# A change to a kernel

A Trainium2 kernel in Tile. Each change is traced through the code before it is run; then its result is given, and at the end why.

## The inputs

From the reference program:

~~~python
D_MODEL = 2048
BATCH = 1
SEQ = 256
DEPTH = 2
HEAD_DIM = 128
CHUNK = 128
QB = 128
N_A_GROUPS = 8
A_WIDTH = N_A_GROUPS * HEAD_DIM
N_B_HEADS = 8
DILATED_CONFIGS = ((128, 1), (512, 4), (2048, 16))
N_B_GROUPS = len(DILATED_CONFIGS)
B_WIDTH = N_B_HEADS * HEAD_DIM
MIX_WIDTH = A_WIDTH + B_WIDTH
IN_WIDTH = 2 * A_WIDTH + N_B_GROUPS * B_WIDTH + 2 * B_WIDTH
D_FF = -(-8 * D_MODEL // (3 * 256)) * 256
ROPE_THETA = 10000.0
EPS = 1e-6
kernel_name = "hybrid_gmlp_dilated_attn_block"
_drawn_inputs = setup_inputs
def setup_inputs(seed: int = 0) -> dict:
    key = jax.random.key(seed)
    ks = jax.random.split(key, 17)
    f32 = jnp.float32
    nrm = lambda k, shape, scale: jax.random.normal(k, shape, f32) * scale
    gain = lambda k, shape: 1.0 + 0.02 * jax.random.normal(k, shape, f32)
    return {
        "x": jax.random.normal(ks[0], (BATCH, SEQ, D_MODEL), f32),
        "mix_norm": gain(ks[1], (DEPTH, D_MODEL)),
        "w_in": nrm(ks[2], (DEPTH, D_MODEL, IN_WIDTH), D_MODEL ** -0.5),
        "a_ln_g": gain(ks[3], (DEPTH, N_A_GROUPS, HEAD_DIM)),
        "a_ln_b": nrm(ks[4], (DEPTH, N_A_GROUPS, HEAD_DIM), 0.02),
        "a_w_s": nrm(ks[5], (DEPTH, N_A_GROUPS, CHUNK, CHUNK), CHUNK ** -0.5),
        "a_b_s": gain(ks[6], (DEPTH, N_A_GROUPS, CHUNK)),
        "q_norm": gain(ks[7], (DEPTH, HEAD_DIM)),
        "k_norm": gain(ks[8], (DEPTH, HEAD_DIM)),
        "a_out_norm": gain(ks[9], (DEPTH, A_WIDTH)),
        "b_out_norm": gain(ks[10], (DEPTH, B_WIDTH)),
        "w_out": nrm(ks[11], (DEPTH, MIX_WIDTH, D_MODEL), MIX_WIDTH ** -0.5),
        "ffn_norm": gain(ks[12], (DEPTH, D_MODEL)),
        "w_gate": nrm(ks[13], (DEPTH, D_MODEL, D_FF), D_MODEL ** -0.5),
        "w_up": nrm(ks[14], (DEPTH, D_MODEL, D_FF), D_MODEL ** -0.5),
        "w_down": nrm(ks[15], (DEPTH, D_FF, D_MODEL), D_FF ** -0.5),
    }
def setup_inputs(seed=0):
    import zlib
    import numpy as np
    out = dict(_drawn_inputs(seed))
    spreads = {}
    factors = {'a_ln_g': 7.763,
     'a_ln_b': 7.719,
     'a_b_s': 4.954,
     'q_norm': 5.402,
     'k_norm': 5.722,
     'a_out_norm': 3.857,
     'b_out_norm': 3.748,
     'ffn_norm': 3.88}
    for name, (base, spread) in spreads.items():
        noise = np.random.default_rng([zlib.crc32(name.encode()), seed]).standard_normal(out[name].shape)
        drawn = base * np.exp(spread * noise) if base else spread * noise
        out[name] = __import__('jax').numpy.asarray(drawn.astype(out[name].dtype))
    for name, factor in factors.items():
        out[name] = (out[name] * factor).astype(out[name].dtype)
    return out
~~~

## The kernel

This version passes the check below. Lines that stand in the diff are not repeated here, as marked.

~~~python
from contextlib import ExitStack
import concourse.bass as bass
import concourse.tile as tile
from concourse import mybir
from concourse._compat import with_exitstack
from concourse.masks import make_identity
F32 = mybir.dt.float32
F32R = mybir.dt.float32r
BF16 = mybir.dt.bfloat16
ACTF = mybir.ActivationFunctionType
ALU = mybir.AluOpType
P = 128
D = 2048
SEQ = 256
NT = SEQ // P
DEPTH = 2
KD = D // P
NG = 8
NH = 8
HH = 4
W = 512
D_FF = 5632
NFF = D_FF // W
KFF = D_FF // P
A_WIDTH = 1024
DIL = ((128, 1), (512, 4), (2048, 16))
NQ = len(DIL)
EPS = 1e-6
BIG = 1e30
KC = 2
RAW_BUFS = 5
W_BUFS = 4
# ... lines 33 to 38 stand in the diff
        self.kts = kts
        self.operand = operand
        self.done = done
@with_exitstack
# ... lines 43 to 48 stand in the diff
    w_p = ctx.enter_context(tc.tile_pool(name="w_p", bufs=W_BUFS))
    tmp = ctx.enter_context(tc.tile_pool(name="tmp", bufs=5))
    st_p = ctx.enter_context(tc.tile_pool(name="st_p", bufs=32))
    mm_p = ctx.enter_context(tc.tile_pool(name="mm_p", bufs=4, space=PSUM))
    sc_p = ctx.enter_context(tc.tile_pool(name="sc_p", bufs=1, space=PSUM))
    sd_p = ctx.enter_context(tc.tile_pool(name="sd_p", bufs=2, space=PSUM))
    def slot(shape, dtype, name):
        return gen.tile(shape, dtype, tag="g", name=name)
    def t2(name, shape=(P, W), dtype=F32):
        return tmp.tile(list(shape), dtype, tag="t2", name=name)
    def stat(name, shape):
        return st_p.tile(list(shape), F32, tag="st", name=name)
    def side(name, shape=(P, 2, SEQ)):
        return sd_p.tile(list(shape), F32, tag="sd", name=name)
    ident = const.tile([P, P], F32, name="ident")
    mhalf = const.tile([P, 16], F32, name="mhalf")
    junk = const.tile([P, W], BF16, name="junk")
    masks = const.tile([P, NQ, P + SEQ], BF16, name="masks")
    cs = const.tile([P, 2, NT, P], F32, name="cs")
    mixg = const.tile([P, DEPTH, KD], F32, name="mixg")
    ffng = const.tile([P, DEPTH, KD], F32, name="ffng")
    aog = const.tile([P, DEPTH, NG], F32, name="aog")
    bog = const.tile([P, DEPTH, NH], F32, name="bog")
# ... lines 72 to 123 stand in the diff
    layers = [Layer() for _ in range(DEPTH)]
    for l, L in enumerate(layers):
        L.l = l
        L.xT = {}
        L.fT = {}
        L.aT = {}
# ... lines 130 to 136 stand in the diff
            hi, lo = table[kt // 4]
            sl = slice(t * P, (t + 1) * P)
            return hi[:, kt % 4, sl], lo[:, kt % 4, sl]
        return get
# ... lines 141 to 246 stand in the diff
                lambda t: b_out[:, t, :], lambda hi, lo: L.bT.__setitem__(half, (hi, lo)),
                lambda k: bog[:, L.l, half * HH + k:half * HH + k + 1], "bT")
        return job
    def attn_unit(L, half, h, t, left):
# ... lines 251 to 350 stand in the diff
                lambda k: aog[:, L.l, blk * HH + k:blk * HH + k + 1], "aT")
            if blk == 1:
                L.r_a = row_scale(L.ass, 2, 1024, f"ra{L.l}")
        return job
# ... lines 355 to 363 stand in the diff
        if j == D // W - 1:
# ... lines 365 to 377 stand in the diff
                yield from x_columns(
                    j, L.fss, L.fT, lambda k: ffng[:, L.l, k:k + 1], scale_done)
# ... lines 380 to 415 stand in the diff
            yield from x_columns(j, N.xss, N.xT, lambda k: mixg[:, N.l, k:k + 1], scale_done)
        return job
    blocks = []
    for l, L in enumerate(layers):
        L.xss = const.tile([P, NT, 4], F32, name=f"xss{l}")
        L.fss = const.tile([P, NT, 4], F32, name=f"fss{l}")
        L.ass = const.tile([P, NT, 2], F32, name=f"ass{l}")
        L.bss = const.tile([P, NT, 2], F32, name=f"bss{l}")
        kd = list(range(KD))
        order = []
        for half in range(2):
            order.append((10 + half, qk_done(L, half, "k")))
            for g in range(NQ):
                order.append((4 + 2 * g + half, qk_done(L, half, g)))
            order.append((12 + half, v_done(L, half)))
        for blk in range(2):
            order.append((2 + blk, gv_done(L, blk)))
            order.append((blk, gu_done(L, blk)))
        for j, done in order:
            blocks.append(Block(aps["w_in"][l, j], kd, operand(L.xT), done))
        blocks[-len(order)].first = L
        for j, part in ((0, "b"), (1, "b"), (0, "a"), (1, "a"), (2, "b"), (2, "a"), (3, "b"), (3, "a")):
            kts = list(range(8)) if part == "a" else list(range(8, 16))
            tab = operand(L.aT if part == "a" else L.bT)
            blocks.append(Block(
                aps["w_out"][l, j], kts, (lambda kt, t, tab=tab: tab(kt % 8, t)), wout_done(L, j, part)))
        for j in range(NFF):
            blocks.append(Block(aps["w_gate"][l, j], kd, operand(L.fT), gate_done(L, j)))
            blocks.append(Block(aps["w_up"][l, j], kd, operand(L.fT), up_done(L, j)))
        for j in range(D // W):
            blocks.append(Block(aps["w_down"][l, j], list(range(KFF)), operand(L.hT), down_done(L, j)))
    chunks = []
    for b in blocks:
        for i in range(0, len(b.kts), KC):
            chunks.append((b, b.kts[i]))
    raw_t = {}
    split_t = {}
    n_dma = [0]
    n_split = [0]
    def dma_to(i):
        while n_dma[0] <= min(i, len(chunks) - 1):
            b, kt = chunks[n_dma[0]]
            r = raw_p.tile([P, KC, W], F32, tag="raw", name="raw")
            nc.sync.dma_start(out=r, in_=b.src[kt // KC])
            raw_t[n_dma[0]] = r
            n_dma[0] += 1
    def split_to(i):
        while n_split[0] <= min(i, len(chunks) - 1):
            n = n_split[0]
            dma_to(n)
# ... lines 466 to 473 stand in the diff
        nc.sync.dma_start(out=mixg, in_=aps["mix_norm"])
        stage = []
        for j in range(4):
            a = slot([P, 4, SEQ], F32, "xstage")
            nc.sync.dma_start(out=a, in_=aps["xT"][j])
            stage.append(a)
            dma_to(j)
        for j in range(4):
            hi = slot([P, 4, SEQ], F32R, "xTh")
            lo = slot([P, 4, SEQ], F32R, "xTl")
            for k in range(4):
                split_scaled(
# ... lines 486 to 519 stand in the diff
                    split_to(c + SPLIT_AHEAD)
                    dma_to(c + DMA_AHEAD)
                    wh, wl = split_t.pop(c)
                    c += 1
                k = n % KC
                for t in range(NT):
                    hi, lo = b.operand(kt, t)
                    nc.tensor.matmul(out=Z[t], lhsT=hi, rhs=wh[:, k, :], start=n == 0, stop=False)
# ... lines 528 to 539 stand in the diff
    a = a.reshape(l, k // (P * KC), KC, P, n // W, W)
    return np.ascontiguousarray(a.transpose(0, 4, 1, 3, 2, 5))
def _constants():
    import ml_dtypes
    import numpy as np
    f = np.float32
    pos = np.arange(SEQ, dtype=f)
    inv = f(1.0) / (f(10000.0) ** (np.arange(0, P, 2, dtype=f) / f(P)))
    ang = (pos[:, None] * inv[None, :]).astype(f)
    cos, sin = np.cos(ang).astype(f), np.sin(ang).astype(f)
    cs = np.stack([np.concatenate([cos, cos], 1), np.concatenate([-sin, sin], 1)])
    cs = np.ascontiguousarray(cs.reshape(2, NT, P, P).transpose(2, 0, 1, 3))
    d = np.arange(SEQ)[:, None] - np.arange(SEQ)[None, :]
    m = np.stack([(d >= 0) & (d % r == 0) & (d <= w) for w, r in DIL], 1)
    m = np.where(m, f(0), f(BIG))
    m = np.concatenate([m[:P, :, :P], m[P:, :, :]], 2)
    return cs, m.astype(ml_dtypes.bfloat16)
def kernel(**inputs):
    import numpy as np
    import concourse.bacc as bacc
    from concourse.bass_utils import run_bass_kernel_spmd
    a = {k: np.asarray(v) for k, v in inputs.items()}
    x = a["x"].reshape(SEQ, D)
    def per_row(g):
        return np.ascontiguousarray(g.reshape(DEPTH, -1, P).transpose(2, 0, 1))
    def with_swap(g):
        h = P // 2
        return np.ascontiguousarray(
            np.stack([g, np.concatenate([g[:, h:], g[:, :h]], 1)], 1)).reshape(DEPTH, 2 * P)
    cs, masks = _constants()
    arrays = {
        "x": np.ascontiguousarray(x),
        "xT": np.ascontiguousarray(x.T.reshape(4, 4, P, SEQ).transpose(0, 2, 1, 3)),
        "mix_norm": per_row(a["mix_norm"]),
        "ffn_norm": per_row(a["ffn_norm"]),
        "a_out_norm": per_row(a["a_out_norm"]),
        "b_out_norm": per_row(a["b_out_norm"]),
        "a_b_s": per_row(a["a_b_s"]),
        "a_ln_g": a["a_ln_g"].reshape(DEPTH, A_WIDTH),
        "a_ln_b": a["a_ln_b"].reshape(DEPTH, A_WIDTH),
        "a_w_s": np.ascontiguousarray(a["a_w_s"].transpose(0, 3, 1, 2)),
        "q_norm": with_swap(a["q_norm"]),
        "k_norm": with_swap(a["k_norm"]),
        "w_in": _lay_w(a["w_in"]),
        "w_out": _lay_w(a["w_out"]),
        "w_gate": _lay_w(a["w_gate"]),
        "w_up": _lay_w(a["w_up"]),
        "w_down": _lay_w(a["w_down"]),
        "cs": cs,
        "masks": masks,
    }
    nc = bacc.Bacc("TRN2", target_bir_lowering=False, num_devices=1)
    aps, feed = {}, {}
    for name, arr in arrays.items():
        feed[f"in_{name}"] = arr
        aps[name] = nc.dram_tensor(
            f"in_{name}", arr.shape, mybir.dt.from_np(arr.dtype), kind="ExternalInput").ap()
    aps["out"] = nc.dram_tensor("out_0", (SEQ, D), F32, kind="ExternalOutput").ap()
    with tile.TileContext(nc) as tc:
        trunk_kernel(tc, aps)
    res = run_bass_kernel_spmd(nc, [feed], core_ids=[0])
    return res.results[0]["out_0"].reshape(1, SEQ, D)
~~~

## The check

Each version is built for the chip and then run in the instruction-level simulator with its race detector on. The run must end, and the outputs must be finite and agree with the reference within bounds. A version can fail by a data race, a semaphore race, a deadlock, NaN or inf, wrong values, a read of memory that it has not written, or a refusal by the build. The simulator fills memory that was never written with NaN and refuses most reads of bytes that still belong to an earlier tile. Tile gives a tile its slot at its first write; tiles of one tag take their slots in the order in which the code first writes them, while other ready work may be reordered; a deadlock over slots is found when the kernel is built. The race detector takes semaphore waits and drains, with what follows from them, as order. Queue order serves between TensorE's matmuls and transposes, except in the row-tile case below; on another engine it does not order a compute instruction's write after an earlier compute instruction's read, whatever the distance. It also counts as data races, when nothing orders them, two engines on one PSUM bank and 32-partition quadrant, reads included; two matmuls from different row tiles of one tiling mode into one bank and quadrant; and two Pool instructions in which different Q7 cores both read or both write the same 16 partitions, the cores being counted from each operand's start partition. A wait on an engine's compute instruction covers its earlier compute instructions. Most reads of SBUF or PSUM bytes last written under another tensor's name are refused, padding included.

## Change 1, to the kernel above

~~~diff
--- before.py
+++ after.py
@@ -33,6 +33,57 @@
 SPLIT_AHEAD = 3
 DMA_AHEAD = SPLIT_AHEAD + RAW_BUFS - 1
 GEN_BUFS = 30
+MM_NS = 214
+MARGIN_NS = 250
+BACKLOG_NS = 2500
+UNITS = 3
+DBG = True
+class Queues:
+    def __init__(self):
+        self.pe = 0.0
+        self.at = {"act": 0.0, "dve": 0.0, "pool": 0.0}
+        self.chain = 0.0
+    def spend(self, engine, ns):
+        start = max(self.at[engine], self.chain, self.pe)
+        self.at[engine] = start + ns
+        self.chain = start + ns + 90
+    def spend_pe(self, ns):
+        self.pe = max(self.pe, self.chain) + ns
+        self.chain = self.pe + 90
+    def backlog(self):
+        return max(self.at["act"], self.at["dve"]) - self.pe
+class Engine:
+    def __init__(self, queues, engine, name, cost):
+        self._q, self._e, self._name, self._cost = queues, engine, name, cost
+    def __getattr__(self, op):
+        f = getattr(self._e, op)
+        def call(**kw):
+            n = 1
+            for d in kw["out"].shape[1:]:
+                n *= d
+            self._q.spend(self._name, self._cost(op, n, kw))
+            return f(**kw)
+        return call
+def act_cost(op, n, kw):
+    return 90 + 0.84 * n + (0 if isinstance(kw.get("scale", 1.0), float) else 90)
+def dve_cost(op, n, kw):
+    if op == "bn_stats":
+        n = 128
+    return 70 + n * (0.52 if op == "tensor_scalar" else 1.05)
+def pool_cost(op, n, kw):
+    return 1000
+class Lease:
+    def __init__(self, q, n):
+        self.q, self.free = q, [0.0] * n
+    def can(self, n):
+        return sum(f <= self.q.pe for f in self.free) >= n
+    def take(self, n=1):
+        if not self.can(n):
+            yield lambda: self.can(n)
+        self.free.sort()
+        del self.free[:n]
+    def give(self, n=1):
+        self.free += [self.q.chain] * n
 class Block:
     def __init__(self, src, kts, operand, done):
         self.src = src
@@ -43,6 +94,15 @@
 def trunk_kernel(ctx: ExitStack, tc: tile.TileContext, aps: dict):
     nc = tc.nc
     PSUM = bass.MemoryType.PSUM
+    q = Queues()
+    act = Engine(q, nc.scalar, "act", act_cost)
+    dve = Engine(q, nc.vector, "dve", dve_cost)
+    pool = Engine(q, nc.gpsimd, "pool", pool_cost)
+    t2_lease = Lease(q, 5)
+    sd_lease = Lease(q, 2)
+    sc_lease = Lease(q, 1)
+    unit_lease = Lease(q, UNITS)
+    mm_lease = Lease(q, 2)
     const = ctx.enter_context(tc.tile_pool(name="const", bufs=1))
     gen = ctx.enter_context(tc.tile_pool(name="gen", bufs=GEN_BUFS))
     raw_p = ctx.enter_context(tc.tile_pool(name="raw_p", bufs=RAW_BUFS))
@@ -72,52 +132,79 @@
     bs = const.tile([P, DEPTH, NG], F32, name="bs")
     xs = [const.tile([P, D], F32, name=f"xs{t}") for t in range(NT)]
     def rsqrt(out, in_, scale, n):
-        s = stat("rsq", [P, n])
-        nc.vector.tensor_scalar(out=s, in0=in_, scalar1=scale, scalar2=EPS, op0=ALU.mult, op1=ALU.add)
-        nc.gpsimd.tensor_tensor(out=out, in0=s, in1=mhalf[:, :n], op=ALU.pow)
+        flat = 1
+        for d in n:
+            flat *= d
+        s = stat("rsq", [P, *n])
+        e = mhalf[:, :flat]
+        if len(n) == 2:
+            e = e.rearrange("p (a b) -> p a b", a=n[0])
+        dve.tensor_scalar(out=s, in0=in_, scalar1=scale, scalar2=EPS, op0=ALU.mult, op1=ALU.add)
+        pool.tensor_tensor(out=out, in0=s, in1=e, op=ALU.pow)
+    def pause(ns):
+        q.chain = max(q.chain, q.pe) + ns
+        yield
+    class Job:
+        def __init__(self, steps):
+            self.steps = steps
+            self.t = q.pe
+            self.when = None
+        def step(self):
+            saved, q.chain = q.chain, self.t
+            try:
+                self.when = next(self.steps)
+            except StopIteration:
+                jobs.remove(self)
+            self.t, q.chain = q.chain, saved
     jobs = []
-    now = [0]
-    def add(gen_):
-        jobs.append([now[0] + 1, gen_])
-    def run_jobs():
+    def add(steps):
+        jobs.append(Job(steps))
+    def run_jobs(limit=BACKLOG_NS):
         for job in list(jobs):
-            if job[0] <= now[0]:
-                try:
-                    job[0] = now[0] + (next(job[1]) or 1)
-                except StopIteration:
-                    jobs.remove(job)
+            if job.t + MARGIN_NS <= q.pe and (job.when is None or job.when()):
+                if q.backlog() <= limit:
+                    job.step()
     def drain(ready):
+        stuck = 0
         while not ready():
-            assert jobs, "operand is never made"
-            now[0] += 1
-            run_jobs()
+            assert stuck < 2000, "operand is never made"
+            stuck += 1
+            q.pe += 100
+            if DBG: print("drain", round(q.pe), q.at, len(jobs), [(round(j.t), j.steps.__name__, j.steps.gi_frame.f_lineno) for j in jobs][:3])
+            run_jobs(1e9)
     def split_scaled(hi, lo, src, g):
-        nc.scalar.activation(out=hi, in_=src, func=ACTF.Copy, scale=g)
-        nc.vector.scalar_tensor_tensor(
+        act.activation(out=hi, in_=src, func=ACTF.Copy, scale=g)
+        dve.scalar_tensor_tensor(
             out=lo, in0=src, scalar=g, in1=hi.bitcast(F32), op0=ALU.mult, op1=ALU.subtract)
     def transpose_pair(src_of, c0, name):
         tp = side(name)
         for i in range(2):
             for t in range(NT):
+                q.spend_pe(108)
                 nc.tensor.transpose(
                     out=tp[:, i, t * P:(t + 1) * P], in_=src_of(t)[:, (c0 + i) * P:(c0 + i + 1) * P],
                     identity=ident)
         return tp
-    def quad_T(src_of, put, g_of, name, delay=2):
+    def quad_T(src_of, put, g_of, name):
+        yield from sd_lease.take(2)
         hi = slot([P, 4, SEQ], F32R, name + "h")
         lo = slot([P, 4, SEQ], F32R, name + "l")
+        tps = [transpose_pair(src_of, 2 * pr, name + "p") for pr in range(2)]
+        yield
         for pr in range(2):
-            tp = transpose_pair(src_of, 2 * pr, name + "p")
-            yield 1
+            tp = tps[pr]
             if g_of is None:
                 sl = slice(2 * pr, 2 * pr + 2)
-                nc.scalar.activation(out=hi[:, sl, :], in_=tp, func=ACTF.Copy)
-                nc.vector.tensor_tensor(
+                act.activation(out=hi[:, sl, :], in_=tp, func=ACTF.Copy)
+                dve.tensor_tensor(
                     out=lo[:, sl, :], in0=tp, in1=hi[:, sl, :].bitcast(F32), op=ALU.subtract)
             else:
                 for i in range(2):
                     k = 2 * pr + i
                     split_scaled(hi[:, k, :], lo[:, k, :], tp[:, i, :], g_of(k))
+            sd_lease.give()
+            if pr == 0:
+                yield
         put(hi, lo)
     class Layer:
         pass
@@ -130,7 +217,8 @@
         L.bT = {}
         L.hT = {}
         L.kv = {}
-        L.attn_done = 0
+        L.s = {}
+        L.tab_ready = False
     def operand(table):
         def get(kt, t):
             drain(lambda: kt // 4 in table)
@@ -141,106 +229,119 @@
     def row_scale(ssq, n, width, name):
         r = const.tile([P, NT], F32, name=name)
         s = stat("rs", [P, NT])
-        nc.vector.tensor_reduce(out=s, in_=ssq, axis=mybir.AxisListType.X, op=ALU.add)
-        rsqrt(r, s, 1.0 / width, NT)
+        dve.tensor_reduce(out=s, in_=ssq, axis=mybir.AxisListType.X, op=ALU.add)
+        rsqrt(r, s, 1.0 / width, (NT,))
         return r
     def layer_consts(L):
         l = L.l
-        yield 7
+        yield from pause(9000)
+        yield from t2_lease.take(2)
         L.tab = slot([P, 4, NT, P], F32, "tab")
-        for i, nm in enumerate(("q_norm", "k_norm")):
-            g = t2("gn", (P, 2, P))
-            nc.sync.dma_start(out=g, in_=aps[nm][l].partition_broadcast(P))
-            yield 2
+        g = [t2("gn", (P, 2, P)) for _ in range(2)]
+        for i, nm in enumerate(("k_norm", "q_norm")):
+            nc.sync.dma_start(out=g[i], in_=aps[nm][l].partition_broadcast(P))
+        yield from pause(6000)
+        for i in range(2):
             for j in range(2):
                 for t in range(NT):
-                    nc.vector.scalar_tensor_tensor(
+                    dve.scalar_tensor_tensor(
                         out=L.tab[:, 2 * i + j, t, :], in0=cs[:, j, t, :],
-                        scalar=-(P ** -0.5) if i == 0 else 1.0, in1=g[:, j, :],
+                        scalar=1.0 if i == 0 else -(P ** -0.5), in1=g[i][:, j, :],
                         op0=ALU.mult, op1=ALU.mult)
-            yield 1
+            t2_lease.give()
+            yield
         L.tab_ready = True
-        yield 2
+        yield from pause(9000)
         L.lng = slot([P, A_WIDTH], F32, "lng")
         L.lnb = slot([P, A_WIDTH], F32, "lnb")
         L.wsT = slot([P, NG, P], F32, "wsT")
         nc.sync.dma_start(out=L.lng, in_=aps["a_ln_g"][l].partition_broadcast(P))
         nc.sync.dma_start(out=L.lnb, in_=aps["a_ln_b"][l].partition_broadcast(P))
         nc.sync.dma_start(out=L.wsT, in_=aps["a_w_s"][l])
-        yield 4
-        nc.gpsimd.affine_select(
+        yield from pause(9000)
+        pool.affine_select(
             out=L.wsT, in_=L.wsT, pattern=[[0, NG], [1, P]], compare_op=ALU.is_ge, fill=0.0,
             base=0, channel_multiplier=-1)
     def qk_done(L, half, which):
         def job(Z):
-            i = 0 if which != "k" else 1
+            i = 0 if which == "k" else 1
+            yield lambda: hasattr(L, "r")
+            ssq = stat("qss", [P, NT, HH])
+            for t in range(NT):
+                for h in range(HH):
+                    act.activation(
+                        out=junk[:, :P], in_=Z[t][:, h * P:(h + 1) * P], func=ACTF.Square,
+                        scale=L.r[:, t:t + 1], accum_out=ssq[:, t, h:h + 1])
+                yield
+            f = stat("qf", [P, NT, HH])
+            rsqrt(f, ssq, 1.0 / P, (NT, HH))
+            yield lambda: L.tab_ready
+            yield from t2_lease.take(4)
+            f2 = stat("qf2", [P, NT, HH])
+            for t in range(NT):
+                dve.tensor_scalar(
+                    out=f2[:, t, :], in0=f[:, t, :], scalar1=L.r[:, t:t + 1], scalar2=None,
+                    op0=ALU.mult)
             ro = []
-            fs = []
-            for t in range(NT):
-                ssq = stat("qss", [P, HH])
-                for h in range(HH):
-                    nc.scalar.activation(
-                        out=junk[:, :P], in_=Z[t][:, h * P:(h + 1) * P], func=ACTF.Square,
-                        scale=L.r[:, t:t + 1], accum_out=ssq[:, h:h + 1])
-                f = stat("qf", [P, HH])
-                rsqrt(f, ssq, 1.0 / P, HH)
-                fs.append(f)
-                yield 1
-            yield 1
-            for t in range(NT):
-                f2 = stat("qf2", [P, HH])
-                nc.vector.tensor_scalar(
-                    out=f2, in0=fs[t], scalar1=L.r[:, t:t + 1], scalar2=None, op0=ALU.mult)
+            pns = []
+            for t in range(NT):
                 pn = t2("pn", (P, HH, P))
-                nc.vector.tensor_tensor(
+                dve.tensor_tensor(
                     out=pn, in0=Z[t].rearrange("p (h d) -> p h d", h=HH),
-                    in1=f2.unsqueeze(2).to_broadcast([P, HH, P]), op=ALU.mult)
+                    in1=f2[:, t, :].unsqueeze(2).to_broadcast([P, HH, P]), op=ALU.mult)
+                pns.append(pn)
+                yield
+            mm_lease.give()
+            for t in range(NT):
+                pn = pns[t]
                 o = t2("ro", (P, HH, P))
-                yield 1
                 A = L.tab[:, 2 * i, t, :]
                 B = L.tab[:, 2 * i + 1, t, :]
                 hf = P // 2
                 for a, b in ((0, hf), (hf, 0)):
-                    nc.vector.tensor_tensor(
+                    dve.tensor_tensor(
                         out=o[:, :, a:a + hf], in0=pn[:, :, b:b + hf],
                         in1=B[:, a:a + hf].unsqueeze(1).to_broadcast([P, HH, hf]), op=ALU.mult)
-                yield 1
-                nc.vector.tensor_tensor(
+                yield
+                dve.tensor_tensor(
                     out=pn, in0=pn, in1=A.unsqueeze(1).to_broadcast([P, HH, P]), op=ALU.mult)
-                nc.vector.tensor_tensor(out=o, in0=o, in1=pn, op=ALU.add)
+                dve.tensor_tensor(out=o, in0=o, in1=pn, op=ALU.add)
+                t2_lease.give()
                 ro.append(o.rearrange("p h d -> p (h d)"))
-                yield 1
-            yield 2
+                yield
+            yield from sd_lease.take(2)
             dst = slot([P, HH, SEQ], F32, f"{which}T")
+            tps = [transpose_pair(lambda t: ro[t], 2 * pr, "qkp") for pr in range(2)]
+            t2_lease.give(2)
+            yield
             for pr in range(2):
-                tp = transpose_pair(lambda t: ro[t], 2 * pr, "qkp")
-                yield 1
-                nc.scalar.activation(out=dst[:, 2 * pr:2 * pr + 2, :], in_=tp, func=ACTF.Copy)
+                act.activation(out=dst[:, 2 * pr:2 * pr + 2, :], in_=tps[pr], func=ACTF.Copy)
+                sd_lease.give()
             L.kv[half, which] = dst
         return job
     def v_done(L, half):
         def job(Z):
             v = slot([P, NT, W], F32, "v")
             for t in range(NT):
-                nc.scalar.activation(out=v[:, t, :], in_=Z[t], func=ACTF.Copy, scale=L.r[:, t:t + 1])
+                act.activation(out=v[:, t, :], in_=Z[t], func=ACTF.Copy, scale=L.r[:, t:t + 1])
+            mm_lease.give()
             L.kv[half, "v"] = v
             b_out = slot([P, NT, W], F32, "b_out")
             L.kv[half, "b"] = b_out
-            yield 2
-            while not all((half, w) in L.kv for w in ("k", 0, 1, 2)):
-                yield 1
+            yield lambda: all((half, w) in L.kv for w in ("k", 0, 1, 2))
             units = [(h, t) for h in range(HH) for t in range(NT)]
             left = [len(units)]
             for h, t in units:
+                yield from unit_lease.take()
+                yield from sc_lease.take()
                 add(attn_unit(L, half, h, t, left))
-                yield 3
-            while left[0]:
-                yield 1
-            yield 3
-            for t in range(NT):
-                nc.scalar.activation(
+                yield
+            yield lambda: not left[0]
+            for t in range(NT):
+                act.activation(
                     out=junk, in_=b_out[:, t, :], func=ACTF.Square,
                     accum_out=L.bss[:, t, half:half + 1])
+            yield
             if half == 1:
                 L.r_b = row_scale(L.bss, 2, 1024, f"rb{L.l}")
             yield from quad_T(
@@ -251,100 +352,119 @@
         n = (t + 1) * P
         kT = L.kv[half, "k"]
         v = L.kv[half, "v"]
+        s = slot([P, NQ + 1, n], F32, "s")
+        p = slot([P, NQ + 1, n], F32, "p")
+        ps = s[:, NQ, :]
+        pT = p[:, NQ, :].rearrange("p (c k) -> p c k", k=P)
         sc = sc_p.tile([P, NQ, SEQ], F32, tag="sc", name="sc")
         for g in range(NQ):
+            q.spend_pe(1.67 * n)
             nc.tensor.matmul(
                 out=sc[:, g, :n], lhsT=L.kv[half, g][:, h, t * P:(t + 1) * P], rhs=kT[:, h, :n],
                 start=True, stop=True)
-        yield 1
-        s = slot([P, NQ, n], F32, "s")
+        yield
         m = stat("m", [P, 1])
         moff = 0 if t == 0 else P
-        nc.vector.tensor_tensor_reduce(
-            out=s, in0=sc[:, :, :n], in1=masks[:, :, moff:moff + n], scale=1.0, scalar=3.0e38,
-            op0=ALU.add, op1=ALU.min, accum_out=m)
-        p = slot([P, NQ, n], F32, "p")
+        dve.tensor_tensor_reduce(
+            out=s[:, :NQ, :], in0=sc[:, :, :n], in1=masks[:, :, moff:moff + n], scale=1.0,
+            scalar=3.0e38, op0=ALU.add, op1=ALU.min, accum_out=m)
+        sc_lease.give()
         lsum = stat("l", [P, 1])
-        nc.scalar.activation(out=p, in_=s, func=ACTF.Exp, scale=-1.0, bias=m, accum_out=lsum)
-        yield 1
-        ps = t2("ps", (P, n))
-        nc.vector.tensor_tensor(out=ps, in0=p[:, 0, :], in1=p[:, 1, :], op=ALU.add)
-        nc.vector.tensor_tensor(out=ps, in0=ps, in1=p[:, 2, :], op=ALU.add)
+        act.activation(
+            out=p[:, :NQ, :], in_=s[:, :NQ, :], func=ACTF.Exp, scale=-1.0, bias=m, accum_out=lsum)
+        yield
+        dve.tensor_tensor(out=ps, in0=p[:, 0, :], in1=p[:, 1, :], op=ALU.add)
+        dve.tensor_tensor(out=ps, in0=ps, in1=p[:, 2, :], op=ALU.add)
         rl = stat("rl", [P, 1])
-        nc.vector.reciprocal(out=rl, in_=lsum)
-        yield 3
+        dve.reciprocal(out=rl, in_=lsum)
+        yield
+        yield from sd_lease.take()
         tp = side("pT", (P, t + 1, P))
         for c in range(t + 1):
+            q.spend_pe(108)
             nc.tensor.transpose(out=tp[:, c, :], in_=ps[:, c * P:(c + 1) * P], identity=ident)
-        yield 1
-        pT = t2("pTs", (P, t + 1, P))
-        nc.scalar.activation(out=pT, in_=tp, func=ACTF.Copy)
-        yield 2
+        yield
+        act.activation(out=pT, in_=tp, func=ACTF.Copy)
+        sd_lease.give()
+        yield
+        yield from sd_lease.take()
         o = side("o", (P, P))
         for c in range(t + 1):
+            q.spend_pe(214)
             nc.tensor.matmul(
                 out=o, lhsT=pT[:, c, :], rhs=v[:, c, h * P:(h + 1) * P], start=c == 0, stop=c == t)
-        yield 1
-        nc.scalar.activation(
+        yield
+        act.activation(
             out=L.kv[half, "b"][:, t, h * P:(h + 1) * P], in_=o, func=ACTF.Copy, scale=rl)
+        sd_lease.give()
+        unit_lease.give()
         left[0] -= 1
     def gv_done(L, blk):
         def job(Z):
+            yield from t2_lease.take(2)
             vh = slot([P, NT, HH, P], F32, "vh")
             vg = []
             for t in range(NT):
                 a = t2("vg")
-                nc.scalar.activation(out=a, in_=Z[t], func=ACTF.Gelu, scale=L.r[:, t:t + 1])
+                act.activation(out=a, in_=Z[t], func=ACTF.Gelu, scale=L.r[:, t:t + 1])
                 vg.append(a)
-            yield 1
-            for t in range(NT):
-                mv = stat("mv", [P, HH, 2])
+            mm_lease.give()
+            yield
+            mv = stat("mv", [P, NT, HH, 2])
+            for t in range(NT):
                 for g in range(HH):
                     bst = stat("bst", [P, 6])
-                    nc.vector.bn_stats(out=bst, in_=vg[t][:, g * P:(g + 1) * P])
-                    nc.vector.bn_aggr(out=mv[:, g, :], in_=bst)
-                rstd = stat("rstd", [P, HH])
-                rsqrt(rstd, mv[:, :, 1], 1.0, HH)
-                yield 1
+                    dve.bn_stats(out=bst, in_=vg[t][:, g * P:(g + 1) * P])
+                    dve.bn_aggr(out=mv[:, t, g, :], in_=bst)
+                yield
+            rstd = stat("rstd", [P, NT, HH])
+            rsqrt(rstd, mv[:, :, :, 1], 1.0, (NT, HH))
+            yield
+            for t in range(NT):
                 for g in range(HH):
-                    nc.vector.tensor_scalar(
+                    dve.tensor_scalar(
                         out=vh[:, t, g, :], in0=vg[t][:, g * P:(g + 1) * P],
-                        scalar1=mv[:, g, 0:1], scalar2=rstd[:, g:g + 1],
+                        scalar1=mv[:, t, g, 0:1], scalar2=rstd[:, t, g:g + 1],
                         op0=ALU.subtract, op1=ALU.mult)
+                t2_lease.give()
+                yield
                 flat = vh[:, t, :, :].rearrange("p h d -> p (h d)")
                 sl = slice(blk * W, (blk + 1) * W)
-                nc.vector.tensor_tensor(out=flat, in0=flat, in1=L.lng[:, sl], op=ALU.mult)
-                nc.vector.tensor_tensor(out=flat, in0=flat, in1=L.lnb[:, sl], op=ALU.add)
-                yield 1
+                dve.tensor_tensor(out=flat, in0=flat, in1=L.lng[:, sl], op=ALU.mult)
+                dve.tensor_tensor(out=flat, in0=flat, in1=L.lnb[:, sl], op=ALU.add)
+                yield
             L.kv["vh", blk] = vh
         return job
     def gu_done(L, blk):
         def job(Z):
             ug = slot([P, NT, HH, P], F32, "ug")
-            ao = slot([P, NT, HH, P], F32, "ao")
-            vh = L.kv["vh", blk]
-            for t in range(NT):
-                nc.scalar.activation(
+            for t in range(NT):
+                act.activation(
                     out=ug[:, t, :, :].rearrange("p h d -> p (h d)"), in_=Z[t], func=ACTF.Gelu,
                     scale=L.r[:, t:t + 1])
-            for pr in range(2):
-                gt = side("gt", (P, 2, NT, P))
-                for i in range(2):
-                    g = 2 * pr + i
-                    nc.tensor.matmul(
-                        out=gt[:, i, :, :], lhsT=L.wsT[:, blk * HH + g, :], rhs=vh[:, :, g, :],
-                        start=True, stop=True)
-                yield 1
-                for i in range(2):
-                    g = 2 * pr + i
-                    nc.vector.scalar_tensor_tensor(
-                        out=ao[:, :, g, :], in0=gt[:, i, :, :],
-                        scalar=bs[:, L.l, blk * HH + g:blk * HH + g + 1], in1=ug[:, :, g, :],
-                        op0=ALU.add, op1=ALU.mult)
-            yield 1
+            mm_lease.give()
+            yield lambda: ("vh", blk) in L.kv
+            vh = L.kv["vh", blk]
+            yield from sd_lease.take(2)
+            ao = slot([P, NT, HH, P], F32, "ao")
+            gts = [side("gt", (P, 2, NT, P)) for pr in range(2)]
+            for g in range(HH):
+                q.spend_pe(427)
+                nc.tensor.matmul(
+                    out=gts[g // 2][:, g % 2, :, :], lhsT=L.wsT[:, blk * HH + g, :],
+                    rhs=vh[:, :, g, :], start=True, stop=True)
+            yield
+            for g in range(HH):
+                dve.scalar_tensor_tensor(
+                    out=ao[:, :, g, :], in0=gts[g // 2][:, g % 2, :, :],
+                    scalar=bs[:, L.l, blk * HH + g:blk * HH + g + 1], in1=ug[:, :, g, :],
+                    op0=ALU.add, op1=ALU.mult)
+                if g % 2:
+                    sd_lease.give()
+            yield
             rows = [ao[:, t, :, :].rearrange("p h d -> p (h d)") for t in range(NT)]
             for t in range(NT):
-                nc.scalar.activation(
+                act.activation(
                     out=junk, in_=rows[t], func=ACTF.Square, accum_out=L.ass[:, t, blk:blk + 1])
             yield from quad_T(
                 lambda t: rows[t], lambda hi, lo: L.aT.__setitem__(blk, (hi, lo)),
@@ -355,9 +475,8 @@
     def x_columns(j, ssq, table, g_of, scale_done):
         cols = slice(j * W, (j + 1) * W)
         for t in range(NT):
-            nc.scalar.activation(
+            act.activation(
                 out=junk, in_=xs[t][:, cols], func=ACTF.Square, accum_out=ssq[:, t, j:j + 1])
-        yield 1
         yield from quad_T(
             lambda t: xs[t][:, cols], lambda hi, lo: table.__setitem__(j, (hi, lo)),
             lambda k: g_of(4 * j + k), "xT")
@@ -365,13 +484,15 @@
             scale_done()
     def wout_done(L, j, part):
         def job(Z):
+            yield lambda: hasattr(L, "r_" + part)
             cols = slice(j * W, (j + 1) * W)
             r = L.r_a if part == "a" else L.r_b
             for t in range(NT):
-                nc.vector.scalar_tensor_tensor(
+                dve.scalar_tensor_tensor(
                     out=xs[t][:, cols], in0=Z[t], scalar=r[:, t:t + 1], in1=xs[t][:, cols],
                     op0=ALU.mult, op1=ALU.add)
-            yield 1
+            mm_lease.give()
+            yield
             if part == "a":
                 def scale_done():
                     L.r2 = row_scale(L.fss, 4, D, f"r2{L.l}")
@@ -380,36 +501,39 @@
         return job
     def gate_done(L, j):
         def job(Z):
-            L.s = []
-            for t in range(NT):
-                s = t2("s")
-                nc.scalar.activation(out=s, in_=Z[t], func=ACTF.Silu, scale=L.r2[:, t:t + 1])
-                L.s.append(s)
-            return
-            yield
+            yield lambda: hasattr(L, "r2")
+            yield from t2_lease.take(2)
+            s = [t2("s") for t in range(NT)]
+            for t in range(NT):
+                act.activation(out=s[t], in_=Z[t], func=ACTF.Silu, scale=L.r2[:, t:t + 1])
+            mm_lease.give()
+            L.s[j] = s
         return job
     def up_done(L, j):
         def job(Z):
-            s = L.s
-            for t in range(NT):
-                nc.vector.scalar_tensor_tensor(
+            s = L.s.pop(j)
+            for t in range(NT):
+                dve.scalar_tensor_tensor(
                     out=s[t], in0=Z[t], scalar=L.r2[:, t:t + 1], in1=s[t],
                     op0=ALU.mult, op1=ALU.mult)
-            yield 2
+            mm_lease.give()
+            yield
             yield from quad_T(
                 lambda t: s[t], lambda hi, lo: L.hT.__setitem__(j, (hi, lo)), None, "hT")
+            t2_lease.give(2)
         return job
     def down_done(L, j):
         def job(Z):
             cols = slice(j * W, (j + 1) * W)
             for t in range(NT):
-                nc.vector.tensor_tensor(
+                dve.tensor_tensor(
                     out=xs[t][:, cols], in0=Z[t], in1=xs[t][:, cols], op=ALU.add)
                 if L.l == DEPTH - 1:
                     nc.sync.dma_start(out=aps["out"][t * P:(t + 1) * P, cols], in_=xs[t][:, cols])
+            mm_lease.give()
             if L.l == DEPTH - 1:
                 return
-            yield 1
+            yield
             N = layers[L.l + 1]
             def scale_done():
                 N.r = row_scale(N.xss, 4, D, f"r1{N.l}")
@@ -466,8 +590,10 @@
             r = raw_t.pop(n)
             wh = w_p.tile([P, KC, W], F32R, tag="wh", name="wh")
             wl = w_p.tile([P, KC, W], F32R, tag="wl", name="wl")
-            nc.scalar.activation(out=wh, in_=r, func=ACTF.Copy)
-            nc.vector.tensor_tensor(out=wl, in0=r, in1=wh.bitcast(F32), op=ALU.subtract)
+            saved, q.chain = q.chain, q.pe
+            act.activation(out=wh, in_=r, func=ACTF.Copy)
+            dve.tensor_tensor(out=wl, in0=r, in1=wh.bitcast(F32), op=ALU.subtract)
+            q.chain = saved
             split_t[n] = (wh, wl)
             n_split[0] += 1
     def first_xT(L):
@@ -486,34 +612,37 @@
                     hi[:, k, :], lo[:, k, :], stage[j][:, k, :], mixg[:, 0, 4 * j + k:4 * j + k + 1])
             L.xT[j] = (hi, lo)
             split_to(j)
-            yield 1
     def first_r(L):
-        yield 6
+        yield from pause(12000)
         for t in range(NT):
             nc.sync.dma_start(out=xs[t], in_=aps["x"][t * P:(t + 1) * P, :])
-        for dst, nm in ((cs, "cs"), (ffng, "ffn_norm"), (aog, "a_out_norm"), (bog, "b_out_norm"),
+            yield from pause(5000)
+        nc.sync.dma_start(out=cs, in_=aps["cs"])
+        for t in range(NT):
+            for j in range(4):
+                act.activation(
+                    out=junk, in_=xs[t][:, j * W:(j + 1) * W], func=ACTF.Square,
+                    accum_out=L.xss[:, t, j:j + 1])
+            yield
+        L.r = row_scale(L.xss, 4, D, "r10")
+        yield from pause(12000)
+        for dst, nm in ((ffng, "ffn_norm"), (aog, "a_out_norm"), (bog, "b_out_norm"),
                         (bs, "a_b_s"), (masks, "masks")):
             nc.sync.dma_start(out=dst, in_=aps[nm])
-        yield 6
-        for t in range(NT):
-            for j in range(4):
-                nc.scalar.activation(
-                    out=junk, in_=xs[t][:, j * W:(j + 1) * W], func=ACTF.Square,
-                    accum_out=L.xss[:, t, j:j + 1])
-            yield 1
-        L.r = row_scale(L.xss, 4, D, "r10")
     with tc.manual_schedule():
         make_identity(nc, ident)
         nc.vector.memset(mhalf, -0.5)
-        add(first_xT(layers[0]))
-        now[0] += 1
-        run_jobs()
+        first_xT(layers[0])
+        q.pe = max(q.at.values())
+        q.chain = q.pe
         add(first_r(layers[0]))
         c = 0
         for b in blocks:
             first = getattr(b, "first", None)
             if first is not None:
                 add(layer_consts(first))
+            drain(lambda: mm_lease.free)
+            mm_lease.free.pop()
             Z = [mm_p.tile([P, W], F32, tag="mm", name=f"Z{t}") for t in range(NT)]
             for n, kt in enumerate(b.kts):
                 if n % KC == 0:
@@ -528,12 +657,10 @@
                     nc.tensor.matmul(out=Z[t], lhsT=hi, rhs=wl[:, k, :], start=False, stop=False)
                     nc.tensor.matmul(
                         out=Z[t], lhsT=lo, rhs=wh[:, k, :], start=False, stop=n == len(b.kts) - 1)
-                now[0] += 1
+                q.pe += 3 * NT * MM_NS
                 run_jobs()
             add(b.done(Z))
-        while jobs:
-            now[0] += 1
-            run_jobs()
+        drain(lambda: not jobs)
 def _lay_w(a):
     import numpy as np
     l, k, n = a.shape
~~~

### Trace

1. The diff, hunk by hunk.
   - Hunk 1 adds a host-side time model (`Queues`, `Engine`, `Lease`, cost functions) and `DBG`. It allocates no chip memory.
   - Hunk 2 makes the wrapped engines and the leases: t2 5, sd 2, sc 1, units 3, mm 2.
   - Hunk 3 rewrites `rsqrt`, the job list, `drain` and `quad_T`, which now fills both sd slots at once.
   - Hunk 4 turns `L.attn_done` into `L.s` and `L.tab_ready`. `row_scale`, `layer_consts`, `qk_done` and `v_done` get time pauses and predicates.
   - Hunk 6 changes `attn_unit`: `s` and `p` grow to NQ+1 planes, and `ps` and `pT` live in the fourth plane. `gv_done` and `gu_done` are regrouped.
   - Hunks 7 to 9 put leases in `x_columns`, `wout_done`, `gate_done`, `up_done` and `down_done`.
   - Hunk 10 makes the splits charge the model. Hunk 11 calls `first_xT` directly and staggers `first_r`, where the `cs` DMA now comes after two `xs` DMAs. Hunk 12 advances `q.pe` in the main loop.

2. PSUM leases. `Z` takes two tiles of tag "mm" out of 4, and `drain(lambda: mm_lease.free)` with `mm_lease.free.pop()` keeps at most two blocks alive. Each `*_done` job calls `mm_lease.give()` after its last read of `Z`. In `qk_done` that read is the `pn` multiply for t = 1, and the give follows it. The sd users take 2 or 1 before calling `side`. `quad_T` gives one after each pair's reads, so a third `side` tile is written only after the readers of an earlier one have been emitted. That closes.

3. The fourth plane in `attn_unit`. `ps = s[:, NQ, :]` is first written by `dve.tensor_tensor(out=ps, in0=p[:, 0, :], ...)` and read by the transposes afterwards. `pT` aliases `p[:, NQ, :]`, with n = (t+1)*128 columns viewed as t+1 blocks of 128, and `act.activation(out=pT, in_=tp, ...)` fills all of it before the matmul. The Exp's input is limited to `s[:, :NQ, :]`, so it never reads the unfilled plane. At t = 1 a tile is 4*256*4 = 4096 bytes, the same as the [4, 256] F32 tiles of tag "g", so the slot size does not grow.

4. `rsqrt` shapes. For `(NT, HH)` the flat count is 8, within the 16 columns of `mhalf`, and the rearrange gives [P, 2, 4]. GpSimd gets SBUF operands only. That is legal on the PSUM rule.

5. Who writes `cs`, and when is it emitted relative to its reader? The only write is `nc.sync.dma_start(out=cs, in_=aps["cs"])` in `first_r`. The reader is `layer_consts`, at `in0=cs[:, j, t, :]`. No predicate links the two; each job has only its own `pause` calls. So the emission order has to be counted in model time.

6. Starting point. After `first_xT`, `q.pe = max(q.at.values())`; call it T0. `add(first_r(...))` makes a job with t = T0. In the main loop block 0 carries `first` (`blocks[-len(order)].first = L`, with 14 entries in `order`), so `add(layer_consts(first))` also gives t = T0. Two mm leases are free, so the drain returns at once. `L.xT` holds 0..3, so the operand drains also return at once. Each kt adds 3*2*214 = 1284 ns.

7. Could the `q.backlog() <= limit` test hold jobs back? A split costs Scalar 90 + 0.84*1024 ≈ 950 and Vector 70 + 1.05*1024 ≈ 1145, so Vector ends about 950 + 90 + 1145 = 2185 after `q.pe`. After the kt's 1284 the backlog is about 900, under 2500. A chunk comes every two kts (2568 ns), so it does not build up. The test therefore holds neither job back.

8. `layer_consts`, times relative to T0.
   - After kt 0 (1284) the first step sets t = 1284 + 9000 = 10284.
   - It resumes when q.pe reaches 10534, which is 9*1284 = 11556. `t2_lease.take(2)` has five free and does not yield. The two `gn` DMAs are emitted, then `pause(6000)` sets t = 17556.
   - It resumes at 17806 or later, which is 14*1284 = 17976, still inside block 0 (16 kts). There it emits the four `dve.scalar_tensor_tensor` that read `cs`.

9. `first_r`, same clock.
   - The first step sets t = 1284 + 12000 = 13284. It resumes at 11*1284 = 14124 with the `xs[0]` DMA, and t becomes 19124.
   - It resumes at 16*1284 = 20544 with the `xs[1]` DMA, and t becomes 25544.
   - Only at 25794 or later, during block 1, does it emit the `cs` DMA.

10. So the first four reads of `cs`, emitted after the 14th kt, precede its only write, which comes after about the 21st kt. The old code loaded `cs` and the other tables together before its table step; the new pauses (9000 + 6000 against 12000 + 5000 + 5000) reverse that. Is there a waiting line that restores it? `L.tab_ready` is set after the reads and guards only the consumers of `L.tab`. Dependency tracking follows program order, and at this read there is no earlier writer to wait for. The bytes of `cs` are unwritten there.

11. The other late tables. `masks`, `bog` and `aog` are loaded after another 12000 ns pause. Their users need q, k and v from several blocks of 16 kts each, so they come later. `L.r` readers wait on `hasattr(L, "r")`. `v_done` has no such wait, but it follows four qk blocks whose mm leases depend on `L.r`. `up_done` does `L.s.pop(j)` without a predicate; the gate job stands earlier in the list and its block ended 16 kts before, so that looks closed. None of these is met sooner than `cs`.

12. Weighing. The reads of `cs` before its load follow from host arithmetic alone, so they occur on every run. Nothing found is met sooner. The forecast is that the check stops on a read of never-written memory, in the `L.tab` multiplies of layer 0. If the builder rejected the unwritten tile instead, the cause would be the same, but the printed lines point to the read itself.

Verdict before the run: it reads memory that it has not written, or goes out of bounds (chance of passing: 5 in 100).

### Result

The version read memory that it had not written, or went out of bounds.

~~~text
RuntimeError: Attempt to read data for sbuf tensor cs_86 (id: 10) accessed memory that's uninitialized
~~~

## Trying a fix

Step 10 found it: `cs_86` in the message is the tile `cs`, read by `layer_consts` at 17976 before its only load, due after 25794. Emitting that load at `first_r`'s 14124 resume supplies the missing order and keeps every pause; delaying the reads would shift slot order too.

~~~diff
--- before.py
+++ after.py
@@ -615,8 +615,8 @@
     def first_r(L):
         yield from pause(12000)
+        nc.sync.dma_start(out=cs, in_=aps["cs"])
         for t in range(NT):
             nc.sync.dma_start(out=xs[t], in_=aps["x"][t * P:(t + 1) * P, :])
             yield from pause(5000)
-        nc.sync.dma_start(out=cs, in_=aps["cs"])
         for t in range(NT):
             for j in range(4):
~~~

The load of `cs` now comes after the 11th kt and its first reads after the 14th, so Tile has a writer to wait for. `first_r` also stands earlier in `jobs`, under the same backlog limit. No tile or byte is added and the model's times stay. What remains is a fault hidden so far. Chance of passing: 77 in 100.

The patched version passed the check.

The run confirms the cause: one moved line and the check passes, and it meets no other fault; the patched version was not run on a chip. It cures, because the modelled pauses now emit the load three kts before the first reads, though no predicate states the order; one there would be sturdier. The place of `first_r` in `jobs` was the same in the version that failed, and would decide only if both steps fell in one `run_jobs` call. `xs` now queues behind `cs`. "would shift slot order too" was not shown: the "k" and q slots follow `L.tab_ready` either way.

## Why change 1 failed

Most reads of never-written memory are refused, this one among them, and in straight code Tile by itself makes a read wait only for a write that stands before it in the program. Before the change `yield 6` put the `cs` load after the 7th kt, and `yield 7` plus `yield 2` put the first reads after the 10th. A chip would compute wrong values too: with the reads issued first, layer 0's `L.tab` is built from leftover SBUF bytes.

The trace in hindsight. The forecast was right, by the true cause. Steps 8 to 10 decided it, and their times recount exactly.

Step 1: "put leases in `x_columns`" is false; that function only loses `yield 1` and changes to `act.activation`, while the lease sits in `quad_T`. That `row_scale` gets time pauses and predicates is false too: it gets only the `dve` wrapper and the tuple for `rsqrt`.

Step 5: "each job has only its own `pause` calls" is false; `layer_consts` also has `yield from t2_lease.take(2)`, which step 8 rightly shows does not yield.

Step 11: "Their users need q, k and v" is false for `aog`; its user `gu_done` needs its own block and `vh`, and comes late only because its block stands after the ten q, k and v blocks. "`L.r` readers wait on `hasattr(L, "r")`" holds for `qk_done` alone: besides `v_done`, `gv_done` and `gu_done` read `L.r` without that wait, and like `v_done` they rest on the order of the blocks.

The result settles the doubt in step 12 whether the build would refuse first: it did not. The `up_done` point in step 11 ("looks closed") rested on a guess about job order; the patched version bears it out, since a missing key at `L.s.pop(j)` would have stopped it. No predicate guards that line still.

To carry over. When a change alters the times at which separate jobs emit their instructions, compute for each table loaded in one job and read in another which is emitted first, because a read emitted before the table's only write has no write to wait for.
